# A change to a kernel

A Trainium2 kernel in raw Bass. Each change is traced through the code before it is run; then its result is given, and at the end why.

## The inputs

From the reference program:

~~~python
D_MODEL = 1024
BATCH = 1
SEQ = 256
DEPTH = 2
CHUNK = 64
HEAD_DIM = 64
SWA_HEADS = 8
SWA_KV_HEADS = 2
SWA_GROUP = SWA_HEADS // SWA_KV_HEADS
SWA_WINDOW = 128
SWA_WIN_CHUNKS = (SWA_WINDOW + CHUNK - 1) // CHUNK
RWKV_HEADS = 4
RWKV_W_RANK = 64
RWKV_A_RANK = 64
RWKV_G_RANK = 128
RWKV_GN_EPS = 64e-5
FOX_HEADS = 4
FOX_BLOCK = 128
DSA_HEADS = 4
IDX_HEADS = 4
IDX_DIM = 64
DSA_TOPK_MAX = 256
DSA_BLOCK = 128
D_FF = 2816
N_EXPERTS = 8
TOP_K = 2
D_FF_EXPERT = 1408
N_DENSE = (DEPTH + 1) // 2
N_MOE = DEPTH // 2
N_BRANCHES = 4
DN_ALPHA = (2 * DEPTH) ** 0.25
DN_BETA = (8 * DEPTH) ** -0.25
LN_EPS = 1e-5
ATTN_SCALE = HEAD_DIM ** -0.5
IDX_SCALE = IDX_DIM ** -0.5
IDX_W_SCALE = IDX_HEADS ** -0.5
SWA_Q = SWA_HEADS * HEAD_DIM
SWA_KV = SWA_KV_HEADS * HEAD_DIM
RWKV_W = RWKV_HEADS * HEAD_DIM
FOX_W = FOX_HEADS * HEAD_DIM
DSA_W = DSA_HEADS * HEAD_DIM
MIX_WIDTHS = (SWA_Q, RWKV_W, FOX_W, DSA_W)
MIX_WIDTH = SWA_Q + RWKV_W + FOX_W + DSA_W
D_IN = sum(IN_GROUPS)
def setup_inputs(seed=0):
    out = dict(first_inputs(seed))
    for name, value in second_inputs(seed + 1).items():
        if name != "x":
            out[name + "_2"] = value
    return out
def setup_inputs(seed=0):
    import zlib
    import numpy as np
    out = dict(_drawn_inputs(seed))
    spreads = {}
    factors = {'swa_sinks': 8.0,
     'rwkv_w_up': 8.0,
     'rwkv_a0': 7.995,
     'rwkv_k_k': 8.0,
     'rwkv_k_a': 3.975,
     'rwkv_gn_g': 4.98,
     'rwkv_gn_b': 7.933,
     'gate_bias': 3.769,
     'router_b': 4.769,
     'b_mod_2': 2.89,
     'norm_mix_2': 8.0,
     'moba_q_norm_2': 8.0,
     'moba_k_norm_2': 8.0,
     'moba_out_norm_2': 8.0,
     'diff_q_norm_2': 8.0,
     'diff_k_norm_2': 8.0,
     'diff_lambda_2': 4.545,
     'diff_subln_2': 8.0,
     'norm_ffn_2': 7.114}
    for name, (base, spread) in spreads.items():
        noise = np.random.default_rng([zlib.crc32(name.encode()), seed]).standard_normal(out[name].shape)
        drawn = base * np.exp(spread * noise) if base else spread * noise
        out[name] = __import__('jax').numpy.asarray(drawn.astype(out[name].dtype))
    for name, factor in factors.items():
        out[name] = (out[name] * factor).astype(out[name].dtype)
    return out
~~~

## The kernel

This version passes the check below. Parts that the changes do not touch are left out, as marked.

~~~python
from contextlib import ExitStack, contextmanager
import math
import numpy as np
import concourse.bass as bass
from concourse import mybir
F32 = mybir.dt.float32
U32 = mybir.dt.uint32
I32 = mybir.dt.int32
ALU = mybir.AluOpType
ACT = mybir.ActivationFunctionType
AX = mybir.AxisListType.X
P = 128
D = 1024
KT = D // P
SEQ = 256
NT = SEQ // P
# ... lines 17 to 19 left out
NC = SEQ // CH
FF = 1408
UNIT_FF = 256
FT = FF // P
# ... lines 24 to 29 stand in the diff
TWO_PI_B = float(np.floor((2 * math.pi - TWO_PI_A) * 2.0 ** 21) / 2.0 ** 21)
TWO_PI_C = 2 * math.pi - TWO_PI_A - TWO_PI_B
PI_IN = 3.1415925
ALPHA = (2 * DEPTH) ** 0.25
# ... lines 34 to 42 left out
SLOTS = 6
SLOT = 2048
UNIT = 256
MOD_HOME = {("ffn1", 0): 0, ("ffn2", 0): 1}
PACK = 3 * P
KEYS = [(0, P), (P, SEQ)]
MOD_UNITS = 6 * D // UNIT
# ... lines 50 to 52 left out
HEAD_GAINS = {"moba_q": "moba_q_norm_2", "moba_k": "moba_k_norm_2", "diff_q": "diff_q_norm_2",
# ... lines 54 to 57 left out
class Signals:
# ... lines 59 to 62 left out
        self.turn = None
    def sem(self, kind):
        if kind not in self.sems:
            self.sems[kind] = self.ctx.enter_context(self.nc.semaphore(kind))
        return self.sems[kind]
    def made(self, kind, *key, by=1):
        self.count[kind] = self.count.get(kind, 0) + by
        self.value[(kind, key)] = (self.count[kind], self.turn is not None)
        return self.sem(kind), by
    def also(self, kind, *key):
        self.value[(kind, key)] = (self.count[kind], self.turn is not None)
    def credit(self, kind):
        return self.known.per_turn[kind] if self.known and kind in CREDITED else 0
    def ready(self, kind, *key, back=0):
        value, looped = self.known.value[(kind, key)] if self.known else (1, False)
        if looped:
            step = self.known.per_turn[kind]
            return self.sem(kind), self.turn * step + (value + self.credit(kind) - back * step)
        return self.sem(kind), value
    @contextmanager
    def turns(self, eng, n, inner=None):
        before = dict(self.count)
        with eng.Fori(0, n) as turn:
            if inner is None:
                self.turn = turn
                yield turn
            else:
                with eng.Fori(0, inner) as place:
                    self.turn = turn * inner + place
                    yield place
        self.turn = None
        for kind, c in self.count.items():
            if c > before.get(kind, 0):
                self.per_turn[kind] = c - before.get(kind, 0)
def build(nc, a, out, known):
    with ExitStack() as ctx:
        S = Signals(nc, ctx, known)
        made, ready = S.made, S.ready
        def sb(name, shape, dt=F32):
            return ctx.enter_context(nc.sbuf_tensor(name, shape, dt))
        ring = sb("ring", [P, SLOTS, SLOT])
        x = sb("x", [P, NT, D])
        xT = sb("xT", [P, KT, SEQ])
        oT = sb("oT", [P, 10, SEQ])
# ... lines 107 to 111 left out
        router = sb("router", [P, KT, N_EXP])
# ... lines 113 to 115 left out
        ident = sb("ident", [P, P])
# ... lines 117 to 126 left out
        small = sb("small", [P, 256])
# ... lines 128 to 131 left out
        ARENA = 27700
        arena = sb("arena", [P, ARENA])
        psum = ctx.enter_context(nc.psum_tensor("psum", [P, 8, 512], F32))
        top = [0]
        def view(*shape, parts=P, at=None):
            n = int(np.prod(shape))
            o = top[0] if at is None else at
            if at is None:
                top[0] += n
            assert o + n <= ARENA, (o, n)
            v = arena[0:parts, o:o + n]
            names = "abcde"[:len(shape)]
            if len(shape) > 1:
                v = v.rearrange("p (%s) -> p %s" % (" ".join(names), " ".join(names)),
                                **{k: s for k, s in zip(names, shape)})
            return v
# ... lines 148 to 175 left out
        top[0] = branch_end
# ... lines 177 to 183 left out
        top[0] = 0
        wb_last = view(5, D)
        prod = view(2, 2, 512)
        mergedT = view(KT, SEQ, at=10 * D)
# ... lines 188 to 202 stand in the diff
        logit = small[:, 32:48].rearrange("p (t e) -> p t e", t=NT)
        top8 = small[:, 48:64].rearrange("p (t e) -> p t e", t=NT)
# ... lines 205 to 211 stand in the diff
        m8 = small[:, 144:152]
        refine = small[:, 112:120]
        ss16, rt16, ri16 = [small[:, 152 + 16 * i:168 + 16 * i] for i in range(3)]
# ... lines 215 to 220 left out
        top[0] = 2560
# ... lines 222 to 236 left out
        top[0] = ARENA - 3 * SLOT - MOD_UNITS * UNIT
# ... lines 238 to 257 left out
        def kview(w):
            return w.rearrange("(k p) c -> p k c", p=P)
# ... lines 260 to 263 left out
        def unit_list(segment):
# ... lines 265 to 284 left out
            elif kind == "in2":
                w = kview(a["w_in_2"][l])
                for i in ORDER2:
                    yield ("in2", l, i), [(0, 256, w[:, :, UNIT * i:UNIT * i + 256])]
        def dense_units(name, w1, w3, w2):
            for s in range(FFN_STEPS):
# ... lines 291 to 302 stand in the diff
        for l in range(DEPTH):
            segments += [("in2", l), ("out2", l), ("ffn2", l)]
        def dense_weights(seg, l):
# ... lines 306 to 308 left out
        def slot_of():
            n = [0]
            def take():
                n[0] += 1
                return (n[0] - 1) % SLOTS
            return take
        def barrier_of(eng):
            n = [0]
            def come():
                n[0] += 1
                eng.drain()
                eng.sem_inc(S.sem("phase_over"), 1)
                eng.wait_ge(S.sem("phase_over"), 4 * n[0])
# ... lines 322 to 325 left out
        @block.sync
        def _(sp):
            take = slot_of()
# ... lines 329 to 347 stand in the diff
                    for unit, parts in dense_units((seg, l), *dense_weights(seg, l)):
# ... lines 349 to 363 stand in the diff
                        load(unit, parts)
            for t in range(NT):
                sp.wait_ge(*ready("dve", "acc", "ffn2", DEPTH - 1, t))
                sp.dma_start(out[0, t * P:(t + 1) * P, :], x[:, t, :]).then_inc(S.sem("stored"), 16)
            sp.wait_ge(S.sem("stored"), 16 * NT)
        @block.gpsimd
        def _(pool):
            barrier = barrier_of(pool)
            def step(ins, *key):
                ins.then_inc(*made("pool", *key))
                pool.wait_ge(S.sem("pool"), S.count["pool"])
# ... lines 375 to 378 left out
            pool.affine_select(out=ident[:], in_=ident[:], compare_op=ALU.not_equal, fill=1.0, base=0,
                               pattern=[[-1, P]], channel_multiplier=1).then_inc(*made("pool", "ident"))
# ... lines 381 to 431 left out
            def turn_tables(l):
                pool.wait_ge(*ready("act", "trig"))
                for i, name in enumerate(("moba_q", "moba_k", "diff_q", "diff_k")):
                    pool.dma_start(turn_g[:, i].rearrange("p a b -> p (a b)"),
                                   a[HEAD_GAINS[name]][l][0:2 * ROPE_HALF].rearrange("(o d) -> o d", o=1)
                                   .broadcast_to([P, 2 * ROPE_HALF])).then_inc(*made("turn_g", l, by=16))
                pool.dma_start(lam_rows[:].rearrange("p i d -> p (i d)"),
                               a["diff_lambda_2"][l].rearrange("i d -> (i d)").rearrange("(o d) -> o d", o=1)
                               .broadcast_to([P, 256])).then_inc(*made("lam_rows", l, by=16))
# ... lines 441 to 457 left out
            for kind in CREDITED:
                if known:
                    pool.sem_inc(S.sem(kind), known.per_turn[kind])
            for b in range(N_BARRIERS):
                barrier()
# ... lines 463 to 470 stand in the diff
                    turn_tables(0)
                    spread_rows(0)
            pool.wait_ge(*ready("pe_job", "out2", 0, NT - 1))
# ... lines 474 to 477 left out
        def _(act):
            barrier = barrier_of(act)
            def step(ins, *key):
                ins.then_inc(*made("act", *key))
            def two(v):
                return v.rearrange("p (a b) -> p a b", a=2)
            def dma(dst, src):
                act.dma_start(dst, src).then_inc(*made("param", by=16))
            def load_rows(l, g, b, *key):
                for i, r in enumerate((g, b)):
                    act.dma_start(rows[:, i, :], r.rearrange("(o d) -> o d", o=1).broadcast_to([P, D]))\
                        .then_inc(*made("rows", *key, by=16))
            def keep_mod_rows(l):
                act.wait_ge(*ready("pe_job", "mod_rows", l, 0))
                step(act.copy(mod_rows[0:97, 0:4, :].rearrange("p c f -> p (c f)"),
                              psum[0:97, 2:4, :].rearrange("p b f -> p (b f)")), "mod_kept", l)
                act.wait_ge(*ready("pe_job", "mod_rows", l, 1))
                step(act.copy(mod_rows[0:97, 4:6, :].rearrange("p c f -> p (c f)"), psum[0:97, 1, :]), "mod_kept", l)
                act.wait_ge(*ready("act", "mod_kept", l))
                for g in range(4):
                    act.dma_start(mod_turned[12 * g:12 * g + 12, :], mod_rows[32 * g:32 * g + 1]
                                  .rearrange("o c (s f) -> o (c s) f", f=P)).then_inc(*made("mod_turned", l, by=16))
# ... lines 500 to 504 left out
            def dense(key):
                for s in range(FFN_STEPS):
                    act.wait_ge(*ready("pe_job", "h1", *key, s))
# ... lines 508 to 536 stand in the diff
                    gates_done[0] += 1
                    cp, b = gate_place(j)
                    act.wait_ge(*ready("pe_job", "gate", l, j))
# ... lines 540 to 569 left out
            def turned(l, i):
# ... lines 571 to 574 left out
            def load_params():
# ... lines 576 to 579 left out
                with nc.allow_non_contiguous_dma(reason="a few vectors of at most 1024 numbers"):
                    for l in range(DEPTH):
                        for name, n in PARAMS:
                            if name == "r_k":
                                src = a["rwkv_r_k"][l].rearrange("(t h) d -> t (h d)", t=2)
                            elif name in HEAD_GAINS:
                                twice = 1 if name == "diff_sub" else 2
                                src = a[HEAD_GAINS[name]][l].rearrange("(o r d) -> o r d", o=1, r=1)\
                                    .broadcast_to([1, twice, P // twice])
                            elif name == "gate_b":
                                src = a["gate_bias"][l].rearrange("b (t p) -> (b t) p", p=P)
                            else:
                                src = a[colmaj[name]][l].rearrange("(t p) -> t p", p=P)
                            c0 = poff[name][0]
# ... lines 594 to 606 left out
            for l in range(DEPTH):
# ... lines 608 to 685 left out
                act.dma_start(wb_last[:], w[:, 5:10, :]).then_inc(*made("wb", l, by=16))
# ... lines 687 to 698 left out
                if l == 1:
                    act.wait_ge(*ready("dve", "router_gap"))
                    step(act.activation(e2, e2, ACT.Exp), "router_exp")
                if l == 0:
                    act.wait_ge(*ready("dve", "angles"))
# ... lines 704 to 710 stand in the diff
                    norm_root(1, "ln2", l)
                    transposed(("b1", 1), 0)
                    act.wait_ge(*ready("dve", "ln", "ln2", l, NT - 1))
                    transposed(("b1", 1), 1)
            def row_sum(which, l, t):
                act.wait_ge(*(ready("dve", "res", l, t) if which == "ffn" else ready("dve", "ln", "ln2", 1, t) if l == 0
# ... lines 717 to 730 left out
            def keep_rows(l):
                for i in range(2):
                    act.wait_ge(*ready("pe_job", "spread", l, i))
# ... lines 734 to 793 left out
            for l in range(DEPTH):
# ... lines 795 to 880 left out
                keep_outs(l, 7)
                warm_roots("ffn", l)
                row_sum("ffn", l, 0)
# ... lines 884 to 890 stand in the diff
            take = slot_of()
            def job(ins, *key):
                ins.then_inc(*made("pe_job", *key))
            def unit(*key):
                slot = take()
                pe.wait_ge(*ready("slot%d" % slot, "unit", *key))
# ... lines 897 to 899 left out
            def turn(src, tag, t, made_by=None):
# ... lines 901 to 935 left out
            def spread(l):
# ... lines 937 to 960 left out
            def channel_tile(dst, w, c0, m, act_t=xT):
                for k in range(KT):
                    ins = pe.matmul(dst, w[:, k * 256 + c0:k * 256 + c0 + m], act_t[:, k, :],
                                    start=(k == 0), stop=(k == KT - 1))
                return ins
# ... lines 966 to 970 left out
            def down(key, s, w2, tiles=(0, 1)):
                last = s == FFN_STEPS - 1
                pe.wait_ge(*ready("dve", "g", *key, s))
                for f in range(2):
                    for t in tiles:
                        for h in range(2):
                            ins = pe.matmul(psum[:, 4 + 2 * t + h, :],
                                            gT[:, s % 3, f * 256 + t * P:f * 256 + t * P + P],
                                            w2[:, f * D + h * 512:f * D + h * 512 + 512],
                                            start=(s == 0 and f == 0), stop=(last and f == 1))
                if tiles[-1] == 1:
                    job(ins, "down", *key, s)
                    used(key, "w2", s)
                elif last:
                    job(ins, "sum", *key)
            def first_step(key, hand_over):
                wt = [unit(key, w, 0) for w in ("w1", "w3")]
# ... lines 988 to 998 left out
            def dense(key, hand_over):
                first_step(key, hand_over)
                w2 = unit(key, "w2", 0)
                for s in range(1, FFN_STEPS):
                    for i, (w, what, eng) in enumerate((("w1", "silu", "act"), ("w3", "g", "dve"))):
                        b = (2 * s + i) % 4
                        if s >= 2:
                            pe.wait_ge(*ready(eng, what, *key, s - 2))
                        wt = unit(key, w, s)
# ... lines 1008 to 1011 left out
                    if s < FFN_STEPS - 1:
                        down(key, s - 1, w2)
                        w2 = unit(key, "w2", s)
# ... lines 1015 to 1018 left out
                w2_last = unit(key, "w2", last)
                down(key, last, w2_last, (0,))
                if key in MOD_HOME:
# ... lines 1022 to 1037 stand in the diff
                pe.matmul(psum[:, 5, 0:8], before[:], assigned[:, 0, :], start=True, stop=True)
                pe.matmul(psum[:, 5, 8:16], ones[:], assigned[:, 0, :], start=True, stop=False)
                pe.matmul(psum[:, 5, 8:16], before[:], assigned[:, 1, :], start=False, stop=True)
# ... lines 1041 to 1099 stand in the diff
                    for k2 in range(4):
                        if t == 0:
                            ws.append(unit(kind, l, k2))
# ... lines 1103 to 1590 left out
        def _(dve):
            barrier = barrier_of(dve)
            def step(ins, *key):
                ins.then_inc(*made("dve", *key))
                dve.wait_ge(S.sem("dve"), S.count["dve"])
            def xstep(ins, *key):
                ins.then_inc(*made("x_dve", *key))
                value = S.count["x_dve"] + S.credit("x_dve")
                dve.wait_ge(S.sem("x_dve"), S.turn * (known.per_turn["x_dve"] if known else 1) + value)
            def free(ins, *key):
                ins.then_inc(*made("dve", *key))
            def two(v):
                return v.rearrange("p (a b) -> p a b", a=2)
# ... lines 1604 to 1635 left out
            def dense(key):
                for s in range(FFN_STEPS):
                    dve.wait_ge(*ready("act", "silu", *key, s))
                    dve.wait_ge(*ready("pe_job", "h3", *key, s))
                    if s >= 3:
                        dve.wait_ge(*ready("pe_job", "down", *key, s - 3))
                    free(dve.tensor_tensor(gT[:, s % 3, :], sil[:, s % 2, :], psum[:, (2 * s + 1) % 4, :],
                                           ALU.mult), "g", *key, s)
                    if key in MOD_HOME and s < FFN_STEPS - 1:
                        pairs = MOD_UNITS // 2
                        for j in range(pairs * s // (FFN_STEPS - 1), pairs * (s + 1) // (FFN_STEPS - 1)):
                            modulation(MOD_HOME[key], 2 * j)
            def add_dense(seg, l, t):
                key = (seg, l)
                dve.wait_ge(*(ready("pe_job", "sum", *key) if t == 0 else ready("pe_job", "down", *key, FFN_STEPS - 1)))
                for h in range(2):
                    xh = x[:, t, h * 512:h * 512 + 512]
                    ys = psum[:, 4 + 2 * t + h, :]
                    if seg == "ffn1":
                        step(dve.scalar_tensor_tensor(out=xh, in0=xh, scalar=ALPHA, in1=ys, op0=ALU.mult,
                                                      op1=ALU.add), "acc", *key, t)
                    else:
# ... lines 1658 to 1675 stand in the diff
                                       .broadcast_to([P, NT, 2, N_EXP]),
# ... lines 1677 to 1715 stand in the diff
                    step(dve.tensor_scalar(ang[:, 1, t * 8:t * 8 + 8], invf[:], ang[:, 0, t:t + 1], None, ALU.mult))
                for dst, quarter in ((1, 0.0), (2, 0.25)):
                    src = ang[:, 1, :] if dst == 1 else ang[:, 0, :]
                    if dst == 1:
                        step(dve.tensor_copy(ang[:, 0, :], ang[:, 1, :]))
                        src = ang[:, 0, :]
# ... lines 1722 to 1860 left out
            for l in range(DEPTH):
# ... lines 1862 to 1985 left out
                for qt, (k0, nk) in enumerate(KEYS):
# ... lines 1987 to 1997 left out
                    src = score[:, 0:nk]
                    for rnd in range(TOPK // 8):
                        step(dve.max(m8, src))
                        step(dve.match_replace(picked[:, rnd % 2, 0:nk], m8, src, TAKEN))
                        src = picked[:, rnd % 2, 0:nk]
# ... lines 2003 to 2027 left out
                if l == 1:
                    for t in range(NT):
                        step(dve.tensor_scalar(acc[:, t, :], x[:, t, :], ALPHA, None, ALU.mult))
                    dve.wait_ge(*ready("pe_job", "router"))
# ... lines 2032 to 2037 left out
                    step(dve.tensor_copy(idxf[:], idx8.bitcast(U32)))
                    step(dve.tensor_tensor(e2, top8[:, :, 1], top8[:, :, 0], ALU.subtract), "router_gap")
                    dve.wait_ge(*ready("act", "router_exp"))
# ... lines 2041 to 2047 stand in the diff
                    dve.wait_ge(*ready("rows", "ln2", 0))
                    for t in range(NT):
                        add_dense("ffn1", 0, t)
# ... lines 2051 to 2178 left out
    _, known = program(arrays, None, bacc)
    nc, _ = program(arrays, known, bacc)
    r = run(nc, [arrays], core_ids=[0])
    return r.results[0]["out_0"]
~~~

## The check

Each version is built for the chip and then run in the instruction-level simulator with its race detector on. The run must end, and the outputs must be finite and agree with the reference within bounds. A version can fail by a data race, a semaphore race, a deadlock, NaN or inf, wrong values, a read of memory that it has not written, or a refusal by the build. The simulator fills memory that was never written with NaN and refuses most reads of bytes that still belong to an earlier tile. The race detector takes semaphore waits and drains, with what follows from them, as order. Queue order serves between TensorE's matmuls and transposes, except in the row-tile case below; on another engine it does not order a compute instruction's write after an earlier compute instruction's read, whatever the distance. It also counts as data races, when nothing orders them, two engines on one PSUM bank and 32-partition quadrant, reads included; two matmuls from different row tiles of one tiling mode into one bank and quadrant; and two Pool instructions in which different Q7 cores both read or both write the same 16 partitions, the cores being counted from each operand's start partition. A wait on an engine's compute instruction covers its earlier compute instructions. Most reads of SBUF or PSUM bytes last written under another tensor's name are refused, padding included.

## Change 1, to the kernel above

~~~diff
--- before.py
+++ after.py
@@ -24,6 +24,8 @@
 STEPS = (FT + 1) // 2
 FFN_STEPS = 2 * FF // UNIT_FF
 N_EXP = 8
+X_ROWS = [(0, 512), (512, 512), (1024, FF - 1024)]
+KEPT, LOOP_SLOTS = 11, 8
 IN_SWA, IN_RWKV, IN_FOX, IN_DSA, IN_GATE = 0, 768, 1792, 2564, 3272
 TOPK = 64
 TWO_PI_A = 6.28125
@@ -188,15 +190,26 @@
         top[0] = 0
         sil = view(2, 512)
         gT = view(3, 512)
-        xgT, yb = view(KT, P), view(D)
-        gather, scatter, scatterT = view(NT, P), view(NT, P), view(NT, P)
-        acc = view(NT, D)
-        number, before = view(P), view(P)
-        number_i = view(P).bitcast(I32)
+        top[0] = 0
+        acc, hT, hx = view(NT, D), view(FT, P), view(FF)
+        xsil, yb = view(FF), view(D)
+        number, before, other = view(P), view(P), view(P)
         onehot, ranked, assigned = view(NT, 2, N_EXP), view(NT, 2, N_EXP), view(NT, N_EXP)
-        rank, over, turn_of, slot1, found, found_slot, found_wt = [view(NT, 2) for _ in range(7)]
-        most, slot_now, wt_now, rounds = view(2), view(NT), view(NT), view(2)
-        rounds_i = view(2).bitcast(I32)
+        rank, over, code = [view(NT, 2) for _ in range(3)]
+        most, rounds, rounds_i = view(2), view(2), view(2).bitcast(I32)
+        gather = view(NT, P)
+        assert top[0] <= 8192
+        top[0] = 8192 + 672
+        xgT = view(2, KT, P)
+        loop_slots = [view(FF) for _ in range(4)] + [xT[:].rearrange("p a b -> p (a b)")[:, 0:FF]]
+        assert top[0] <= ARENA - 3 * SLOT - MOD_UNITS * UNIT + NT * D
+        top[0] = ARENA - 3 * SLOT - MOD_UNITS * UNIT + 2 * NT * D
+        loop_slots += [view(FF) for _ in range(3)]
+        kept_slots = ([ring[:].rearrange("p s c -> p (s c)")[:, FF * i:FF * i + FF] for i in range(8)]
+                      + [oT[:].rearrange("p a b -> p (a b)")[:, 0:FF]] + [view(FF) for _ in range(2)])
+        scatter, scatterT = view(NT, P), view(NT, P)
+        number_i = scatter[:, 0, :].bitcast(I32)
+        assert len(kept_slots) == KEPT and len(loop_slots) == LOOP_SLOTS
         stat = small[:, 0:24].rearrange("p (t h s) -> p t h s", t=NT, h=2)
         mv = small[:, 24:28].rearrange("p (t s) -> p t s", t=NT)
         sd, rs = small[:, 28:30], small[:, 30:32]
@@ -205,7 +218,7 @@
         idx8 = small[:, 64:80].rearrange("p (t e) -> p t e", t=NT)
         idxf = small[:, 80:96].rearrange("p (t e) -> p t e", t=NT)
         wts = small[:, 96:100].rearrange("p (t e) -> p t e", t=NT)
-        e2, turn_no = small[:, 100:102], small[:, 102:103]
+        e2 = small[:, 100:102]
         comb, picks = small[:, 104:106], small[:, 106:110].rearrange("p (t e) -> p t e", t=NT)
         mx, nm, den, es, rc = [small[:, 208 + 8 * i:216 + 8 * i].rearrange("p (b q h) -> p b q h", b=2, q=NT)
                                for i in range(5)]
@@ -291,12 +304,23 @@
                 yield (name, "w1", s), [(0, UNIT_FF, kview(w1)[:, :, s * UNIT_FF:(s + 1) * UNIT_FF])]
                 yield (name, "w3", s), [(0, UNIT_FF, kview(w3)[:, :, s * UNIT_FF:(s + 1) * UNIT_FF])]
                 yield (name, "w2", s), [(None, D, kview(w2)[:, 2 * s:2 * s + 2, :])]
-        def ffn_units(name, w1, w3, w2):
-            for s in range(STEPS):
-                n = min(2, FT - 2 * s)
-                yield (name, "w1", s), [(0, n * P, kview(w1)[:, :, s * 256:s * 256 + n * P])]
-                yield (name, "w3", s), [(0, n * P, kview(w3)[:, :, s * 256:s * 256 + n * P])]
-                yield (name, "w2", s), [(None, D, kview(w2)[:, 2 * s:2 * s + n, :])]
+        def expert_units():
+            for x_ in range(N_EXP):
+                for w in ("w1", "w3"):
+                    src = kview(a["exp_" + w][0][x_])
+                    for k in range(KT):
+                        yield (w, x_, k), FF, src[:, k, :]
+                src = a["exp_w2"][0][x_].rearrange("(f p) d -> p f d", p=P)
+                for j in range(FT):
+                    yield ("w2", x_, j), D, src[:, j, :]
+        x_units = list(expert_units())
+        x_place = {unit[0]: u for u, unit in enumerate(x_units)}
+        def loop_slot(u):
+            return (u - KEPT) % LOOP_SLOTS
+        def loop_users(u):
+            return range(KEPT + loop_slot(u), len(x_units), LOOP_SLOTS)
+        def x_landed(u, turn):
+            return turn * (16 * len(loop_users(u))) + 16 * (loop_users(u).index(u) + 1)
         segments = []
         for l in range(DEPTH):
             segments += [("in", l), ("gate", l), ("out", l), ("ffn1", l) if l == 0 else ("moe", l)]
@@ -329,19 +353,17 @@
             order = []
             for t in range(NT):
                 sp.dma_start(x[:, t, :], a["x"][0, t * P:(t + 1) * P, :]).then_inc(*made("x_in%d" % t, by=16))
-            def load(unit, parts, loop=""):
+            def load(unit, parts):
                 slot = take()
                 if len(order) >= SLOTS:
-                    old, old_back = order[-SLOTS]
-                    sp.wait_ge(*ready("x_pe" if loop else "pe_job", "unit", *old, back=old_back))
+                    sp.wait_ge(*ready("pe_job", "unit", *order[-SLOTS][0]))
                 for c0, n, src in parts:
                     k = src.shape[1]
                     if c0 is None:
                         dst = ring[:, slot, 0:k * D].rearrange("p (k c) -> p k c", k=k)
                     else:
                         dst = ring[:, slot, :].rearrange("p (k c) -> p k c", k=KT)[:, :, c0:c0 + n]
-                    inc = made(loop + "slot%d" % slot, "unit", *unit, by=16)
-                    sp.dma_start(dst, src).then_inc(*inc)
+                    sp.dma_start(dst, src).then_inc(*made("slot%d" % slot, "unit", *unit, by=16))
                 order.append((unit, 0))
             for seg, l in segments:
                 if seg in ("ffn1", "ffn2"):
@@ -349,15 +371,21 @@
                         load(unit, parts)
                 elif seg == "moe":
                     sp.wait_ge(*ready("pe_job", "unit", *order[-1][0]))
+                    for u in range(KEPT):
+                        _, w, src = x_units[u]
+                        sp.dma_start(kept_slots[u][:, 0:w], src).then_inc(S.sem("x_kept%d" % u), 16)
                     sp.wait_ge(*ready("dve", "rounds"))
+                    sp.wait_ge(*ready("pe_job", "router"))
                     n_rounds = sp.value_load(rounds_i[0:1, 0:1], min_val=1, max_val=2)
-                    with S.turns(sp, n_rounds, N_EXP) as e:
-                        here = list(ffn_units(("moe", l), a["exp_w1"][0, e], a["exp_w3"][0, e], a["exp_w2"][0, e]))
-                        del order[:]
-                        order.extend([(unit, 1) for unit, _ in here[-SLOTS:]])
-                        for unit, parts in here:
-                            load(unit, parts, "x_")
-                    sp.wait_ge(*ready("pe_job", "spread", 0, 0))
+                    with S.turns(sp, n_rounds):
+                        for u in range(KEPT, len(x_units)):
+                            _, w, src = x_units[u]
+                            if u >= KEPT + LOOP_SLOTS:
+                                sp.wait_ge(*ready("x_pe", "unit", *x_units[u - LOOP_SLOTS][0]))
+                            else:
+                                sp.wait_ge(*ready("x_pe", "unit", *x_units[loop_users(u)[-1]][0], back=1))
+                            sp.dma_start(loop_slots[loop_slot(u)][:, 0:w], src)\
+                                .then_inc(S.sem("x_slot%d" % loop_slot(u)), 16)
                     del order[:]
                 else:
                     for unit, parts in unit_list((seg, l)):
@@ -463,8 +491,8 @@
                 if b == BARRIERS_1 - 1:
                     fetch_modulation(0)
                 if b == 2 * BARRIERS_1 - 1:
-                    step(pool.iota(number_i[:], [[1, P]], base=0, channel_multiplier=0))
-                    step(pool.tensor_copy(number[:], number_i[:]))
+                    step(pool.iota(number_i, [[1, P]], base=0, channel_multiplier=0))
+                    step(pool.tensor_copy(number[:], number_i))
                     step(pool.memset(before[:], 1.0))
                     pool.affine_select(out=before[:], in_=before[:], compare_op=ALU.is_ge, fill=0.0, base=-1,
                                        pattern=[[1, P]], channel_multiplier=-1).then_inc(*made("pool", "numbers"))
@@ -508,29 +536,43 @@
                     if s >= 2:
                         act.wait_ge(*ready("dve", "g", *key, s - 2))
                     step(act.activation(sil[:, s % 2, :], psum[:, (2 * s) % 4, :], ACT.Silu), "silu", *key, s)
-            def ffn(seg, l):
-                if seg == "moe":
-                    act.wait_ge(*ready("pe_job", "gather0"))
-                    step(act.copy(xgT[:].rearrange("p (b k) c -> p b (k c)", b=2), psum[:, 6:8, :]), "xg0")
-                    act.wait_ge(*ready("dve", "rounds"))
-                    n_turns = act.value_load(rounds_i[0:1, 1:2], min_val=N_EXP, max_val=2 * N_EXP)
-                    with S.turns(act, n_turns):
-                        for s in range(STEPS):
-                            n = P * min(2, FT - 2 * s)
-                            act.wait_ge(*ready("x_pe", "h1", s))
-                            act.wait_ge(*ready("x_dve", "g", (s - 2) % STEPS, back=0 if s >= 2 else 1))
-                            act.activation(sil[:, s % 2, 0:n], psum[:, (2 * s) % 4, 0:n], ACT.Silu)\
-                                .then_inc(*made("x_act", "silu", s))
-                        act.wait_ge(*ready("x_pe", "down", STEPS - 1))
-                        act.copy(yb[:].rearrange("p (b c) -> p b c", b=2), psum[:, 4:6, :])\
-                            .then_inc(*made("x_act", "yb"))
-                        act.wait_ge(*ready("x_pe", "gather"))
-                        act.copy(xgT[:].rearrange("p (b k) c -> p b (k c)", b=2), psum[:, 6:8, :])\
-                            .then_inc(*made("x_act", "xg"))
-                else:
-                    dense((seg, l))
-                    if (seg, l) in MOD_HOME:
-                        keep_mod_rows(MOD_HOME[(seg, l)])
+            def experts():
+                act.wait_ge(*ready("dve", "rounds"))
+                n_rounds = act.value_load(rounds_i[0:1, 0:1], min_val=1, max_val=2)
+                def xstep(ins, *key):
+                    ins.then_inc(*made("x_act", *key))
+                def keep_tokens(x_):
+                    act.wait_ge(*ready("x_pe", "gather", x_))
+                    xstep(act.copy(xgT[:, x_ % 2, 0:4, :].rearrange("p k c -> p (k c)"), psum[:, 6, :]), "xg", x_)
+                def silu(x_):
+                    for j, (c0, n) in enumerate(X_ROWS):
+                        act.wait_ge(*ready("x_pe", "h1", x_, j))
+                        xstep(act.activation(xsil[:, c0:c0 + n], psum[:, j, 0:n], ACT.Silu), "silu", x_, j)
+                def keep_scatter(x_):
+                    act.wait_ge(*ready("x_pe", "scatterT", x_))
+                    xstep(act.copy(scatterT[:].rearrange("p t c -> p (t c)"), psum[:, 6, 0:SEQ]), "scatterT", x_)
+                def keep_hidden(x_, j):
+                    c0, n = X_ROWS[j]
+                    act.wait_ge(*ready("x_pe", "turned", x_, j))
+                    xstep(act.copy(hT[:, c0 // P:(c0 + n) // P, :].rearrange("p f c -> p (f c)"), psum[:, j, 0:n]),
+                          "hT", x_, j)
+                def keep_out(x_):
+                    act.wait_ge(*ready("x_pe", "y", x_))
+                    xstep(act.copy(yb[:], psum[:, 6:8, :].rearrange("p b c -> p (b c)")), "y", x_)
+                with S.turns(act, n_rounds):
+                    keep_tokens(0)
+                    for x_ in range(N_EXP):
+                        silu(x_)
+                        if x_ + 1 < N_EXP:
+                            keep_tokens(x_ + 1)
+                        keep_scatter(x_)
+                        keep_hidden(x_, 0)
+                        keep_hidden(x_, 2)
+                        keep_out(x_)
+            def feed_forward(seg, l):
+                dense((seg, l))
+                if (seg, l) in MOD_HOME:
+                    keep_mod_rows(MOD_HOME[(seg, l)])
             def gates(l, n, banks):
                 for _ in range(n):
                     j = gates_done[0] % 16
@@ -704,7 +746,10 @@
                     for side, sign in ((0, -1.0), (1, 1.0)):
                         step(act.activation(trig_sin[:, :, side, :], two(ang[:, 1, :]), ACT.Sin, scale=sign))
                     step(act.activation(trig_cos[:], two(ang[:, 2, :]), ACT.Sin), "trig")
-                ffn("ffn1" if l == 0 else "moe", l)
+                if l == 0:
+                    feed_forward("ffn1", 0)
+                else:
+                    experts()
                 if l == 0:
                     warm_roots("ln2", l)
                     norm_root(0, "ln2", l)
@@ -884,7 +929,7 @@
                 modulate("ffn", l, 0)
                 row_sum("ffn", l, 1)
                 modulate("ffn", l, 1)
-                ffn("ffn2", l)
+                feed_forward("ffn2", l)
         @block.tensor
         def _(pe):
             barrier = barrier_of(pe)
@@ -1022,16 +1067,6 @@
                     add_mod(MOD_HOME[key], 1)
                 down(key, last - 1, w2, (1,))
                 down(key, last, w2_last, (1,))
-            def gather_tokens():
-                for k in range(KT):
-                    for t in range(NT):
-                        ins = pe.matmul(psum[:, 6 + k // 4, (k % 4) * P:(k % 4) * P + P], x[:, t, k * P:k * P + P],
-                                        gather[:, t, :], start=(t == 0), stop=(t == NT - 1))
-                return ins
-            def turn_scatter():
-                for t in range(NT):
-                    ins = pe.transpose(psum[:, 4, t * P:t * P + P], scatter[:, t, :], ident[:])
-                return ins
             def experts():
                 pe.wait_ge(*ready("pool", "numbers"))
                 pe.wait_ge(*ready("dve", "assigned"))
@@ -1041,59 +1076,94 @@
                 pe.matmul(psum[:, 5, 16:24], ones[:], assigned[:, 0, :], start=True, stop=False)
                 job(pe.matmul(psum[:, 5, 16:24], ones[:], assigned[:, 1, :], start=False, stop=True), "ranks")
                 pe.wait_ge(*ready("dve", "rounds"))
-                pe.wait_ge(*ready("dve", "matrices0"))
-                job(gather_tokens(), "gather0")
-                job(turn_scatter(), "turned0")
-                pe.wait_ge(*ready("act", "xg0"))
-                pe.wait_ge(*ready("dve", "scatterT0"))
-                n_turns = pe.value_load(rounds_i[0:1, 1:2], min_val=N_EXP, max_val=2 * N_EXP)
+                n_rounds = pe.value_load(rounds_i[0:1, 0:1], min_val=1, max_val=2)
                 def xjob(ins, *key):
                     ins.then_inc(*made("x_pe", *key))
                 def xunit(*key):
-                    slot = take()
-                    pe.wait_ge(*ready("x_slot%d" % slot, "unit", *key))
-                    return ring[:, slot, :]
-                def down(s, w2):
-                    n = min(2, FT - 2 * s)
-                    pe.wait_ge(*ready("x_dve", "g", s))
-                    for f in range(n):
-                        for h in range(2):
-                            ins = pe.matmul(psum[:, 4 + h, :], gT[:, s % 3, f * P:f * P + P],
-                                            w2[:, f * D + h * 512:f * D + h * 512 + 512],
-                                            start=(s == 0 and f == 0), stop=(s == STEPS - 1 and f == n - 1))
-                    xjob(ins, "down", s)
-                    S.also("x_pe", "unit", ("moe", 1), "w2", s)
-                with S.turns(pe, n_turns):
-                    pe.wait_ge(*ready("x_act", "xg", back=1))
-                    w2 = None
-                    for s in range(STEPS):
-                        n = min(2, FT - 2 * s)
-                        for i, (w, what, eng) in enumerate((("w1", "silu", "x_act"), ("w3", "g", "x_dve"))):
-                            b = (2 * s + i) % 4
-                            if s < 2:
-                                pe.wait_ge(*ready("x_dve", "acc", s, back=1))
-                            else:
-                                pe.wait_ge(*ready(eng, what, s - 2))
-                            wt = xunit(("moe", 1), w, s)
-                            for f in range(n):
-                                ins = channel_tile(psum[:, b, f * P:f * P + P], wt, f * P, P, xgT)
-                            xjob(ins, "h1" if i == 0 else "h3", s)
-                            S.also("x_pe", "unit", ("moe", 1), w, s)
-                        if s == 1:
-                            pe.wait_ge(*ready("x_act", "yb", back=1))
-                        if s >= 1:
-                            down(s - 1, w2)
-                        w2 = xunit(("moe", 1), "w2", s)
-                    down(STEPS - 1, w2)
-                    pe.wait_ge(*ready("x_dve", "matrices"))
-                    xjob(gather_tokens(), "gather")
-                    pe.wait_ge(*ready("x_act", "yb"))
+                    u = x_place[key]
+                    if u < KEPT:
+                        pe.wait_ge(S.sem("x_kept%d" % u), 16)
+                        return kept_slots[u]
+                    pe.wait_ge(S.sem("x_slot%d" % loop_slot(u)), x_landed(u, S.turn))
+                    return loop_slots[loop_slot(u)]
+                def gather_tokens(x_):
+                    pe.wait_ge(*ready("x_dve", "gather", x_))
+                    for k in range(KT):
+                        for t in range(NT):
+                            ins = pe.matmul(psum[:, 6 + k // 4, (k % 4) * P:(k % 4) * P + P],
+                                            x[:, t, k * P:k * P + P], gather[:, t, :],
+                                            start=(t == 0), stop=(t == NT - 1))
+                    xjob(ins, "gather", x_)
+                def spread_unit(w, x_, k):
+                    wt = xunit(w, x_, k)
+                    for j, (c0, n) in enumerate(X_ROWS):
+                        ins = pe.matmul(psum[:, 3 * (w == "w3") + j, 0:n], xgT[:, x_ % 2, k, :], wt[:, c0:c0 + n],
+                                        start=(k == 0), stop=(k == KT - 1))
+                        if k == KT - 1:
+                            xjob(ins, "h1" if w == "w1" else "h3", x_, j)
+                    if k < KT - 1:
+                        xjob(ins, "unit", w, x_, k)
+                    else:
+                        S.also("x_pe", "unit", w, x_, k)
+                def scatter_rows(x_, t):
+                    if t == 0:
+                        pe.wait_ge(*ready("x_act", "y", x_))
+                    else:
+                        pe.wait_ge(*ready("x_dve", "acc", x_, 0))
+                    for d in range(2):
+                        ins = pe.matmul(psum[:, 6 + d, :], scatterT[:, t, :], yb[:, 512 * d:512 * d + 512],
+                                        start=True, stop=True)
+                    xjob(ins, "scattered", x_, t)
+                def turn_scatter(x_):
+                    if x_ + 1 < N_EXP:
+                        pe.wait_ge(*ready("x_dve", "scatter", x_))
+                        pe.wait_ge(*ready("x_act", "xg", x_ + 1))
+                    else:
+                        pe.wait_ge(*ready("x_dve", "acc", x_ - 1, 1))
                     for t in range(NT):
-                        for h in range(2):
-                            ins = pe.matmul(psum[:, 2 * t + h, :], scatterT[:, t, :], yb[:, h * 512:h * 512 + 512],
-                                            start=True, stop=True)
-                        xjob(ins, "scattered", t)
-                    xjob(turn_scatter(), "turned")
+                        ins = pe.transpose(psum[:, 6, t * P:t * P + P], scatter[:, t, :], ident[:])
+                    xjob(ins, "scatterT", x_)
+                def turn_hidden(x_, j):
+                    c0, n = X_ROWS[j]
+                    pe.wait_ge(*ready("x_dve", "g", x_, j))
+                    for f in range(n // P):
+                        ins = pe.transpose(psum[:, j, f * P:f * P + P], hx[:, c0 + f * P:c0 + f * P + P], ident[:])
+                    xjob(ins, "turned", x_, j)
+                def down_unit(x_, j):
+                    if j in (0, 8):
+                        pe.wait_ge(*ready("x_act", "hT", x_, j // 4))
+                    elif j == 4:
+                        pe.wait_ge(*ready("x_dve", "hT", x_, 1))
+                    wt = xunit("w2", x_, j)
+                    for d in range(2):
+                        ins = pe.matmul(psum[:, 6 + d, :], hT[:, j, :], wt[:, 512 * d:512 * d + 512],
+                                        start=(j == 0), stop=(j == FT - 1))
+                    xjob(ins, "unit", "w2", x_, j)
+                    if j == FT - 1:
+                        S.also("x_pe", "y", x_)
+                with S.turns(pe, n_rounds):
+                    gather_tokens(0)
+                    pe.wait_ge(*ready("x_act", "xg", 0))
+                    pe.wait_ge(*ready("x_dve", "xg", 0))
+                    for x_ in range(N_EXP):
+                        for k in range(KT):
+                            spread_unit("w1", x_, k)
+                            if x_ > 0 and k in (2, 5):
+                                scatter_rows(x_ - 1, k // 3)
+                        for k in range(KT):
+                            spread_unit("w3", x_, k)
+                            if k == 2 and x_ + 1 < N_EXP:
+                                gather_tokens(x_ + 1)
+                            elif k == 5:
+                                turn_scatter(x_)
+                        for j in range(3):
+                            turn_hidden(x_, j)
+                        for j in range(FT):
+                            down_unit(x_, j)
+                        if x_ + 1 < N_EXP:
+                            pe.wait_ge(*ready("x_dve", "xg", x_ + 1))
+                    scatter_rows(N_EXP - 1, 0)
+                    scatter_rows(N_EXP - 1, 1)
             def out_rows(kind, l, src):
                 ws = []
                 for t in range(NT):
@@ -1658,18 +1728,6 @@
                         gs = xs[:, t, h * 512:h * 512 + 512]
                         step(dve.tensor_tensor(gs, ys, grow[:, 1, h * 512:h * 512 + 512], ALU.mult))
                         step(dve.tensor_tensor(xh, gs, xh, ALU.add), "acc", *key, t)
-            def matrices(do):
-                do(dve.tensor_scalar(found[:], turn_of[:], turn_no, None, ALU.is_equal))
-                do(dve.tensor_tensor(found_slot[:], found[:], slot1[:], ALU.mult))
-                do(dve.tensor_reduce(slot_now[:], found_slot[:], AX, ALU.add))
-                do(dve.tensor_tensor(found_wt[:], found[:], wts, ALU.mult))
-                do(dve.tensor_reduce(wt_now[:], found_wt[:], AX, ALU.add))
-                do(dve.tensor_scalar(slot_now[:], slot_now[:], -1.0, None, ALU.add))
-                do(dve.tensor_scalar(turn_no, turn_no, 1.0, None, ALU.add))
-                for t in range(NT):
-                    do(dve.tensor_scalar(gather[:, t, :], number[:], slot_now[:, t:t + 1], None, ALU.is_equal))
-                    do(dve.tensor_scalar(scatter[:, t, :], number[:], slot_now[:, t:t + 1], wt_now[:, t:t + 1],
-                                         ALU.is_equal, ALU.mult), "matrices" if do is xstep else "matrices0")
             def experts():
                 dve.wait_ge(*ready("pool", "numbers"))
                 step(dve.tensor_tensor(onehot[:], number[:, 0:N_EXP].unsqueeze(1).unsqueeze(1)
@@ -1677,39 +1735,69 @@
                                        idxf[:, :, 0:2].unsqueeze(3).broadcast_to([P, NT, 2, N_EXP]), ALU.is_equal))
                 step(dve.tensor_tensor(assigned[:], onehot[:, :, 0, :], onehot[:, :, 1, :], ALU.add), "assigned")
                 dve.wait_ge(*ready("pe_job", "ranks"))
+                step(dve.tensor_reduce(most[:, 0:1], psum[:, 5, 16:24], AX, ALU.max))
+                step(dve.tensor_scalar(rounds[:, 0:1], most[:, 0:1], float(P), 1.0, ALU.is_gt, ALU.add))
+                step(dve.tensor_copy(rounds_i[:, 0:1], rounds[:, 0:1]), "rounds")
                 for c in range(2):
                     step(dve.tensor_tensor(ranked[:, :, c, :], onehot[:, :, c, :],
                                            psum[:, 5, 0:16].rearrange("p (t e) -> p t e", t=NT), ALU.mult))
                 step(dve.tensor_reduce(rank[:], ranked[:], AX, ALU.add))
                 step(dve.tensor_scalar(over[:], rank[:], float(P), None, ALU.is_ge))
-                step(dve.scalar_tensor_tensor(out=turn_of[:], in0=over[:], scalar=float(N_EXP), in1=idxf[:, :, 0:2],
+                step(dve.scalar_tensor_tensor(out=code[:], in0=over[:], scalar=float((N_EXP - 1) * P), in1=rank[:],
                                               op0=ALU.mult, op1=ALU.add))
-                step(dve.scalar_tensor_tensor(out=slot1[:], in0=over[:], scalar=-float(P), in1=rank[:],
+                step(dve.scalar_tensor_tensor(out=code[:], in0=idxf[:, :, 0:2], scalar=float(P), in1=code[:],
                                               op0=ALU.mult, op1=ALU.add))
-                step(dve.tensor_scalar(slot1[:], slot1[:], 1.0, None, ALU.add))
-                step(dve.tensor_reduce(most[:, 0:1], psum[:, 5, 16:24], AX, ALU.max))
-                step(dve.tensor_scalar(rounds[:, 0:1], most[:, 0:1], float(P), 1.0, ALU.is_gt, ALU.add))
-                step(dve.tensor_scalar(rounds[:, 1:2], rounds[:, 0:1], float(N_EXP), None, ALU.mult))
-                step(dve.tensor_copy(rounds_i[:], rounds[:]), "rounds")
-                matrices(step)
-                dve.wait_ge(*ready("pe_job", "turned0"))
-                step(dve.tensor_copy(scatterT[:], two(psum[:, 4, 0:SEQ])), "scatterT0")
-                n_turns = dve.value_load(rounds_i[0:1, 1:2], min_val=N_EXP, max_val=2 * N_EXP)
-                with S.turns(dve, n_turns):
-                    matrices(xstep)
-                    for s in range(STEPS):
-                        n = P * min(2, FT - 2 * s)
-                        dve.wait_ge(*ready("x_act", "silu", s))
-                        dve.wait_ge(*ready("x_pe", "h3", s))
-                        dve.tensor_tensor(gT[:, s % 3, 0:n], sil[:, s % 2, 0:n], psum[:, (2 * s + 1) % 4, 0:n],
-                                          ALU.mult).then_inc(*made("x_dve", "g", s))
+                n_rounds = dve.value_load(rounds_i[0:1, 0:1], min_val=1, max_val=2)
+                def pick_tokens(x_):
+                    if x_ > 0:
+                        dve.wait_ge(*ready("x_pe", "gather", x_ - 1))
                     for t in range(NT):
-                        dve.wait_ge(*ready("x_pe", "scattered", t))
-                        for h in range(2):
-                            part_of = acc[:, t, h * 512:h * 512 + 512]
-                            xstep(dve.tensor_tensor(part_of, part_of, psum[:, 2 * t + h, :], ALU.add), "acc", t)
-                    dve.wait_ge(*ready("x_pe", "turned"))
-                    xstep(dve.tensor_copy(scatterT[:], two(psum[:, 4, 0:SEQ])), "scatterT")
+                        xstep(dve.tensor_scalar(other[:], number[:], code[:, t, 1:2], None, ALU.is_equal))
+                        xstep(dve.scalar_tensor_tensor(out=gather[:, t, :], in0=number[:], scalar=code[:, t, 0:1],
+                                                       in1=other[:], op0=ALU.is_equal, op1=ALU.add), "gather", x_)
+                def weigh_tokens(x_):
+                    if x_ > 0:
+                        dve.wait_ge(*ready("x_pe", "scatterT", x_ - 1))
+                    for t in range(NT):
+                        xstep(dve.tensor_scalar(scatter[:, t, :], number[:], code[:, t, 0:1], wts[:, t, 0:1],
+                                                ALU.is_equal, ALU.mult))
+                        xstep(dve.tensor_scalar(other[:], number[:], code[:, t, 1:2], wts[:, t, 1:2],
+                                                ALU.is_equal, ALU.mult))
+                        xstep(dve.tensor_tensor(scatter[:, t, :], scatter[:, t, :], other[:], ALU.add), "scatter", x_)
+                    xstep(dve.tensor_scalar(code[:], code[:], -float(P), None, ALU.add))
+                def keep_tokens(x_):
+                    dve.wait_ge(*ready("x_pe", "gather", x_))
+                    dve.tensor_copy(xgT[:, x_ % 2, 4:8, :].rearrange("p k c -> p (k c)"), psum[:, 7, :])\
+                        .then_inc(*made("x_dve", "xg", x_))
+                def gate(x_):
+                    for j, (c0, n) in enumerate(X_ROWS):
+                        dve.wait_ge(*ready("x_act", "silu", x_, j))
+                        dve.wait_ge(*ready("x_pe", "h3", x_, j))
+                        dve.tensor_tensor(hx[:, c0:c0 + n], xsil[:, c0:c0 + n], psum[:, 3 + j, 0:n], ALU.mult)\
+                            .then_inc(*made("x_dve", "g", x_, j))
+                def keep_hidden(x_):
+                    dve.wait_ge(*ready("x_pe", "turned", x_, 1))
+                    dve.tensor_copy(hT[:, 4:8, :].rearrange("p f c -> p (f c)"), psum[:, 1, :])\
+                        .then_inc(*made("x_dve", "hT", x_, 1))
+                def add_rows(x_):
+                    for t in range(NT):
+                        dve.wait_ge(*ready("x_pe", "scattered", x_, t))
+                        dve.tensor_tensor(acc[:, t, :], acc[:, t, :], psum[:, 6:8, :].rearrange("p b c -> p (b c)"),
+                                          ALU.add).then_inc(*made("x_dve", "acc", x_, t))
+                with S.turns(dve, n_rounds):
+                    pick_tokens(0)
+                    keep_tokens(0)
+                    for x_ in range(N_EXP):
+                        weigh_tokens(x_)
+                        if x_ > 0:
+                            add_rows(x_ - 1)
+                        if x_ + 1 < N_EXP:
+                            pick_tokens(x_ + 1)
+                            keep_tokens(x_ + 1)
+                        gate(x_)
+                        keep_hidden(x_)
+                    add_rows(N_EXP - 1)
+                    dve.wait_ge(*ready("x_dve", "acc", N_EXP - 1, 1))
             def angles():
                 step(dve.tensor_copy(ang[:, 0, 0:NT], pos[:]))
                 for t in range(NT):
@@ -2041,7 +2129,6 @@
                     step(dve.tensor_scalar(wts[:, :, 0], e2, 1.0, None, ALU.add))
                     step(dve.reciprocal(wts[:, :, 0], wts[:, :, 0]))
                     step(dve.tensor_tensor(wts[:, :, 1], wts[:, :, 0], e2, ALU.mult))
-                    step(dve.memset(turn_no, 0.0))
                 if l == 0:
                     angles()
                     dense(("ffn1", 0))
~~~

### Trace

1. The hunks, in order.
 - Constants: `X_ROWS`, `KEPT, LOOP_SLOTS = 11, 8`.
 - Arena views are relaid, with weight slots in `ring`, `oT`, `xT` and the arena.
 - `turn_no` goes.
 - `expert_units`, `loop_slot` and `x_landed` replace `ffn_units`.
 - SP: kept loads, then a loop over rounds on `x_slot0..7`; the wait on `"spread", 0, 0` goes.
 - Pool: `number_i` now lies over `scatter`.
 - Act, PE and DVE: the loop runs over rounds with eight unrolled experts, on PSUM banks 0-7 and semaphores `x_act`, `x_pe`, `x_dve`.

2. Arena sums, in floats. From 0: `acc` to 2048, `hT` 3456, `hx` 4864, `xsil` 6272, `yb` 7296, `number` 7424, `before` 7552, `other` 7680, the small ones 7778, `gather` 8034; the assert allows 8192. From 8864: `xgT` to 10912, four slots to 16544; the limit is 27700-6144-6144+2048 = 17460. From 19508: three loop slots to 23732, two kept to 26548, `scatter` 26804, `scatterT` 27060, under 27700. The ring needs 8*1408 = 11264 of 12288; `oT` has 2560, `xT` 2048. Everything fits.

3. Does Pool's early write of `number` hit live merge data? `wb_last` ends at 5120, `prod` at 7168, and `mergedT` is 10240-12288. `number` starts at 7296 and `number_i` at 26548, so neither touches these. The views placed after `branch_end`, and those in 15412 upward, are left out; what lies there cannot be settled.

4. SP kept loads follow `sp.wait_ge(*ready("pe_job", "unit", *order[-1][0]))`, the last output unit of layer 1. PE completes matmuls in order, as the Trainium skill's TensorE page states, so its reads of the ring and `oT` are over. `xT` is loop slot 4, loaded after the added wait on `"router"`. Loop slot 0 (10912) overlaps `mergedT`, also finished.

5. Slot arithmetic. There are 8*(8+8+11) = 216 units, 205 of them looped. Unit 11 has slot 0 and first wait target 16. Its SP wait is `back=1` on the last user: turn 0 asks for value + credit - step = value, which Pool's credit of one step meets. Unit 19 waits for unit 11's PE job; PE waits 32 for unit 19. Unit 215 is slot 204%8 = 4 and waits for unit 207. In turn 1, unit 11 waits for the real last user. Could two DMAs share one semaphore in flight? Each reload follows a PE job that waited for the preceding landing, so 16 means that DMA alone. The Trainium skill's DMA page demands exactly this.

6. The removed wait: does the next segment overwrite ring bytes still read? After `del order[:]` the first six loads wait for nothing. In its last turn, however, SP waited for unit 207, whose job follows kept units 0-10 of that turn on PE. The ring is free. Both `take` counters now skip the experts; formerly each advanced by 18, so the modulo-six phase is unchanged.

7. Routing numbers. A normal code is 128*idx + rank; an overflow adds 896, giving 1024 + 128*idx + (rank-128). Each `weigh_tokens` subtracts 128. Expert 3 sees code-384, and turn 1 starts at code-1024, where overflow tokens land in 0..127 and the others are negative. `pick_tokens(x_+1)` comes after expert x_'s subtraction and before the next one, so gather and scatter agree.

8. `"rounds"` is now signalled before DVE reads bank 5 for `ranked`. Can PE's w3 write overtake that? PE's first loop matmul waits for `x_dve gather 0`, after those steps. Ordered.

9. Banks 6 and 7, expert 0: gather(0) is read by Act (6) and DVE (7), and PE waits for both `xg`. gather(1) waits for its DVE matrix. `turn_scatter(0)` writes bank 6 after `x_act xg 1`, while DVE may read bank 7: another bank. `down_unit` j=0 waits for `x_act hT 0`, behind Act's scatter copy, and `turn_hidden` waited for `g`, behind DVE's read of bank 7. Middle expert 3: scatter(2,0) waits for `y 2`, scatter(2,1) for `acc 2,0`; gather(4) waits for a DVE step after `add_rows(2)`. Expert 7: `turn_scatter` takes `acc 6,1`, which covers both bank and `scatter`. No pair is loose.

10. Banks 0-5: transposes into bank j wait for `g j`, which waited for `silu j`, so Act's read is over. Next expert's w1 follows the three `hT` waits; j=8 gives 8//4 = 2, matching `X_ROWS[2]` with tiles 8-10. w3 follows the same `g` waits. Gather's `start` clears only bits in its bank, and its column groups run one after another, so earlier columns keep data.

11. SBUF reuse. `xsil`: Act's next write waits for `h1`, behind PE's wait for all `g`. `hx`: gate waits for `h3`, behind PE's transposes. `hT`: behind the preceding down jobs. `xgT[x_%2]`: its gather follows expert x_-1. `scatter` and `gather`: DVE waits for PE's earlier reads; at turn 1's start `scattered 7` proves them. `yb` and `scatterT` are rewritten only after later PE jobs. `acc` reads follow `xstep` waits, and the loop ends with `acc 7,1`.

12. Deadlock? DVE: pick 0, keep 0, weigh 0, pick 1, keep 1 (awaits gather 1 at w3 k=2). Act: silu 0 needs only w1, then xg 1. PE k=5 needs scatter 0 and xg 1, both earlier. Then gate 0, transposes, down, y 0, scatter(0), add(0) after weigh 1, which needs scatterT 0. The chain moves. SP loads in PE's consumption order.

13. Operands: GpSimd touches only SBUF; each matmul writes at most 512 fp32, one bank; DVE instructions take one PSUM input each. `rounds_i[:, 0:1]` is written before every load of it. Legal.

14. Leaving the loop, PE may run ahead while DVE reads banks 6-7. PE's `spread` lines are left out. Formerly banks 0-4 (DVE) and 6-7 (Act) could be pending there, so the set shrinks to 6-7; its own waits remain unseen.

15. Weighing: no printed line yields a failure. The riskiest new access is bank 6 reused for gather, scatter transpose, y and scattered rows, closed by `pe.wait_ge(*ready("x_act", "xg", x_ + 1))` and the `acc` waits. Residual doubt lies in unseen arena tenants and the post-loop PSUM use. The forecast is a pass.

Verdict before the run: it passes the check (chance of passing: 75 in 100).

### Result

The version passed the check.

## Why change 1 passed

A near version failed with a data race:

~~~text
PsumBankConflict: PSUM bank conflict (core 0): PE WRITE(psum) and the earlier DVE READ(psum) both use PSUM bank 6, partitions 0-31, and nothing orders them: the earlier instruction is DVE instruction #988 and engine PE is only synchronized with DVE instructions through #987.
Prior Instruction I-12788 : DVE TensorTensor wait:S[x_pe]>=R[DVE_tmp_12785] out=[dt.float32@arena_set+1024:[[27700, 128], [1, 1024]]] in=[dt.float32@arena_set+1024:[[27700, 128], [1, 1024]], dt.float32@psum_set+3072:[[4096, 128], [1, 1024]]] op=AluOpType.add  update:S[x_dve]++1
[cut]
~~~

From that version to this one:

~~~diff
--- before.py
+++ after.py
@@ -1116,7 +1116,9 @@
                     xjob(ins, "scattered", x_, t)
                 def turn_scatter(x_):
-                    pe.wait_ge(*ready("x_dve", "scatter", x_))
                     if x_ + 1 < N_EXP:
+                        pe.wait_ge(*ready("x_dve", "scatter", x_))
                         pe.wait_ge(*ready("x_act", "xg", x_ + 1))
+                    else:
+                        pe.wait_ge(*ready("x_dve", "acc", x_ - 1, 1))
                     for t in range(NT):
                         ins = pe.transpose(psum[:, 6, t * P:t * P + P], scatter[:, t, :], ident[:])
~~~

The tightest place is the last expert's scatter transpose into bank 6. On DVE, `weigh_tokens(7)` comes before `add_rows(6)`, which reads banks 6 and 7. For earlier experts, `pe.wait_ge(*ready("x_act", "xg", x_ + 1))` also proves the preceding `add_rows` done: the gather behind it waited for `pick_tokens(x_ + 1)`, which DVE issues after that add. Expert 7 has no next gather. There `pe.wait_ge(*ready("x_dve", "acc", x_ - 1, 1))` does the work: it waits for `acc` 6, 1, and so covers the earlier scatter steps too.

The near version waited only for `"scatter", x_`. Its message names `I-12788`, a DVE add reading `psum_set+3072` (bank 6) and writing `arena_set+1024` (`acc` for t = 1). PE was ordered only through #987; #988 was loose. `scatter_rows(6, 1)` had already waited for `acc` 6, 0, which fits #987. The message prints no PE instruction, so its being `turn_scatter(7)` is likely, supported by the only lines that differ.

The deciding rule, from the check's text and the message: two engines on one bank and quadrant need an order. The Trainium skill's PSUM page makes it a hardware error as well.

The trace in hindsight. The forecast was right. Step 9 decided it: "`turn_scatter` takes `acc 6,1`, which covers both bank and `scatter`" is the line that separates this version from the failing one. Step 11 is false in two clauses. One says that the gather for `xgT[x_%2]` follows expert x_-1: PE issues gather(x_) inside expert x_-1, after its w3 unit k=2, and it follows expert x_-2, the last reader of that half, so the reuse is still safe. The other is "`acc` reads follow `xstep` waits". Between `add_rows(6)` and `add_rows(7)` DVE runs only `gate(7)` and `keep_hidden(7)`, with no `xstep`; the order there comes through PE, whose `turn_scatter(7)` waits for `acc` 6, 1 before `scattered` 7. The space sums, 216 units and routing codes recount correctly, except that at turn 1's start only expert 0's overflow tokens lie in 0..127; those of expert e start at 128*e and come down by 128 per expert. Step 5 rests on the unseen contents of `CREDITED`; steps 3 and 14 leave unseen lines open. The pass settles the arena tenants and the use of PSUM after the loop for the checker only.

To carry over. When a loop over experts is unrolled and a PSUM bank is shared by several uses, check the last trip separately: where the next trip's work is skipped, find which wait still proves the other engine's last read of that bank.
